# A change to a kernel

A Trainium2 kernel in raw Bass. Each change is traced through the code before it is run; then its result is given, and at the end why.

## The inputs

From the reference program:

~~~python
D_MODEL = 1024
BATCH = 1
SEQ = 256
DEPTH = 1
HEAD_DIM = 64
A_HEADS = 8
B_HEADS = 8
IDX_HEADS = 8
IDX_DIM = 64
DILATED_PATTERNS = ((128, 1), (512, 4), (2048, 16))
TOPK_MAX = 256
D_A = A_HEADS * HEAD_DIM
D_B = B_HEADS * HEAD_DIM
D_FF = ((8 * D_MODEL + 767) // 768) * 256
ROPE_THETA = 10000.0
RMS_EPS = 1e-6
BLOCK = 128
ATTN_SCALE = HEAD_DIM ** -0.5
IDX_SCALE = (IDX_DIM ** -0.5) * (IDX_HEADS ** -0.5)
IN_SPLITS = (D_A, D_A, D_A, D_B, HEAD_DIM, HEAD_DIM, IDX_HEADS * IDX_DIM, IDX_DIM, IDX_HEADS, D_MODEL, D_MODEL)
IN_OFFSETS = tuple(int(o) for o in np.cumsum(IN_SPLITS)[:-1])
D_IN = int(sum(IN_SPLITS))
MIX_WIDTH = D_MODEL
N_HEADS = (MIX_WIDTH // 2) // HEAD_DIM
N_KV_HEADS = 2
ATTN_WIDTH = N_HEADS * HEAD_DIM
KV_WIDTH = N_KV_HEADS * HEAD_DIM
CONV_CH = MIX_WIDTH - ATTN_WIDTH
CONV_GROUPS = CONV_CH // HEAD_DIM
CONV_W = 31
IN_WIDTH = ATTN_WIDTH + 2 * KV_WIDTH + 2 * CONV_CH
Q_BLOCK = 128
GRID_W = 64
ROPE_AXIS_DIM = HEAD_DIM // 2
def setup_inputs(seed=0):
    out = dict(first_inputs(seed))
    for name, value in second_inputs(seed + 1).items():
        if name != "x":
            out[name + "_2"] = value
    return out
def setup_inputs(seed=0):
    import zlib
    import numpy as np
    out = dict(_drawn_inputs(seed))
    spreads = {}
    factors = {'norm1_g_2': 3.384,
     'q_norm_g_2': 8.0,
     'k_norm_g_2': 8.0,
     'conv_b_2': 15.24,
     'conv_ln_g_2': 13.416,
     'conv_ln_b_2': 24.819,
     'norm2_g_2': 10.3,
     'final_g_2': 8.218}
    for name, (base, spread) in spreads.items():
        noise = np.random.default_rng([zlib.crc32(name.encode()), seed]).standard_normal(out[name].shape)
        drawn = base * np.exp(spread * noise) if base else spread * noise
        out[name] = __import__('jax').numpy.asarray(drawn.astype(out[name].dtype))
    for name, factor in factors.items():
        out[name] = (out[name] * factor).astype(out[name].dtype)
    return out
~~~

## The kernel

This version passes the check below. Parts that the changes do not touch are left out, as marked.

~~~python
from contextlib import ExitStack
import numpy as np
import concourse.bass as bass
from concourse import mybir
F32 = mybir.dt.float32
F32R = mybir.dt.float32r
U32 = mybir.dt.uint32
ALU = mybir.AluOpType
ACT = mybir.ActivationFunctionType
AX_X = mybir.AxisListType.X
P = 128
T = 256
TT = T // P
D = 1024
KD = D // P
HD = 64
NH = 8
FF = 2816
KF = FF // P
TOPK = 64
TAPS = 31
PAD = (TAPS - 1) // 2
POOL_TAPS = 17
PE_TAPS = 28
# ... lines 25 to 31 stand in the diff
ETOP = 16
NGATE = 2 * KD
CC = 4
EPS = 1e-6
NNORM = 6
TURNED = (0, 1, 3, 4)
SCALE = HD ** -0.5
IDX_SCALE = (HD ** -0.5) * (NH ** -0.5)
MASKED = -1e30
TAKEN = -3e38
GRAIN = 2048
POOL_CUTS = 4
RING = 3
GRANULES = (["qi0", "qi1", "small", "qb0", "qb1", "qa0", "qa1", "ka0", "ka1", "va0", "va1"]
            + [f"gate{f}" for f in range(NGATE // 2)] + [f"up{u}" for u in range(KD // 2)]
            + [f"wo{q}" for q in range(4)]
            + [f"{n}{j}" for j in range(KF // 2) for n in ("ffg", "ffu")] + [f"dn{j}" for j in range(KF // 2)]
            + ["conv0", "conv1", "kv", "q20", "q21", "conv2", "conv3"] + [f"wp{q}" for q in range(4)]
            + [f"wq{h}" for h in range(NH)])
NGRAN = len(GRANULES)
LATE = 5
WIDE = {"qi": 0, "qb": 0, "qa": 0, "ka": 0, "va": 0, "q2": 0, "wo": 0, "wp": 1}
def slot_source(n):
    name = GRANULES[n]
    kind, i = name[:-1], name[-1:]
    if kind not in WIDE:
        return None
    i, first = int(i), n - int(i)
    if WIDE[kind]:
        return first + 2 * (i % 2), i // 2
# ... lines 62 to 74 left out
C_ID, C_COS, C_SIN, C_ACOS, C_ASIN = 0, 128, 256, 384, 512
C_MEAN, C_IOTA, C_LOGC, C_CAUSAL = 640, 768, 784, 784 + 512
# ... lines 77 to 82 left out
    half = HD // 2
# ... lines 84 to 114 left out
    def plan(self, pool, name, bank=None):
# ... lines 116 to 121 left out
    def bank(self, name):
        return self.banks[self.at[name][0]]
# ... lines 124 to 161 left out
def plan_psum(ps):
    def norm(i, banks=None, beside=None):
        for half in range(2):
# ... lines 165 to 208 left out
    for half in range(2):
# ... lines 210 to 218 left out
        for half in range(2):
# ... lines 220 to 247 left out
    for t in range(TT):
        for half in range(2):
            ps.plan(None, ("mix", t, half), bank=(0, 1, 2, 5)[t * 2 + half])
def kernel_body(nc, x_in, stream, consts_in, params_in, norm_final, norm2_g, final_g,
                           peer_u, peer_v, out):
    with ExitStack() as ctx:
        def sb(name, shape, dt=F32):
            return ctx.enter_context(nc.sbuf_tensor(name, shape, dt))
        def sem(name):
            return ctx.enter_context(nc.semaphore(name))
# ... lines 258 to 289 left out
        u_cols = [m0 + i * D for i in range(2 * EARLY_U)] + [GRAIN + i * D for i in range(2 * (BATCHES - EARLY_U))]
        v_cols = [0, D] + [RING * GRAIN + i * D for i in range(2 * BATCHES - 4)] + [x0 + 4 * D, x0 + 5 * D]
        u_rows = [at(f"u_row{i}", col, [P, D]) for i, col in enumerate(u_cols)]
        v_rows = [at(f"v_row{i}", col, [P, D]) for i, col in enumerate(v_cols)]
        assert RING == 3 and RING * GRAIN + (2 * BATCHES - 4) * D <= m0
        assert r0 + 2048 + 128 + 256 <= x0
        X = at("residual", x0, [P, TT, D])
# ... lines 297 to 299 left out
        diag = at("diag", x0 + 2 * D, [P, ETOP, P])
# ... lines 301 to 303 left out
        hn = at("hn", x0 + 8 * D, [P, TT, D])
# ... lines 305 to 329 left out
        rstd = sb("rstd", [P, 2 * NNORM])
# ... lines 331 to 342 left out
        s_top = sb("s_top", [P, 2, ETOP])
        s_idx = sb("s_idx", [P, 2, ETOP], U32)
        c_top = sb("c_top", [P, 3, ETOP])
        c_pos = sb("c_pos", [P, ETOP], U32)
        c_digit = sb("c_digit", [P, 2, ETOP], U32)
        c_part = sb("c_part", [P, 2, ETOP])
        expert = sb("expert", [P, 3, ETOP], U32)
        c_scalars = sb("c_scalars", [P, 3, 3, 1])
        c_neg, c_sum, c_rs = (c_scalars[:, i] for i in range(3))
        c_exp = sb("c_exp", [P, 3, ETOP])
        dots = sb("dots", [P, ETOP])
        gelu = sb("gelu", [P, ETOP])
        mixw = sb("mixw", [P, ETOP])
        ident = consts[:, C_ID:C_ID + P]
# ... lines 357 to 360 left out
        final_gain = consts[:, C_LOGC:C_LOGC + D]
# ... lines 362 to 373 left out
        ps = Psum(banks, filled, emptied)
# ... lines 375 to 383 left out
        final_done = sem("final_gain_in")
# ... lines 385 to 405 left out
        act_step = sem("act_step")
        dve_step = sem("dve_step")
        head_sq_done = sem("head_sq_done")
        head_var_done = sem("head_var_done")
        head_root_done = sem("head_root_done")
        conv_sig = sem("conv_sig")
        conv_done = sem("conv_done")
        center_done = sem("center_done")
        root_diag_done = sem("root_diagonal_done")
        spread_done = sem("root_spread_done")
        ff_scaled = sem("gate_scaled")
        conv_scaled = sem("conv_scaled")
        columns_done = sem("norm_final_columns_in")
        square_done = sem("square_done")
        lvar_done = sem("lvar_done")
        lroot_done = sem("lroot_done")
        lnorm_done = sem("lnorm_done")
        pool_step = sem("pool_step")
        tap_diag_done = sem("tap_diag_done")
        gained = sem("gained")
        conv_high = sem("conv_high")
        conv_out = sem("conv_out")
        match_done = sem("match_done")
        first_query = sem("first_query_copied")
        first_experts = sem("first_half_of_experts")
        rstd_done = sem("token_rstd_done")
        u_free = sem("u_batches_free")
        v_free = sem("v_batches_free")
        u_in = [sem(f"u_in{m}") for m in range(BATCHES)]
        v_in = [sem(f"v_in{m}") for m in range(BATCHES)]
        experts_ready = sem("experts_ready")
        cexp_done = sem("cexp_done")
# ... lines 438 to 444 stand in the diff
        def tap_weight(tap, c):
            return params[:, G_TAP + c * TAPS + tap:G_TAP + c * TAPS + tap + 1]
        def first_tap(eng, acc, c):
            return eng.tensor_scalar(acc, conv_in[:, c, 0:T], tap_weight(0, c),
                                     params[:, G_CONV + c:G_CONV + c + 1], ALU.mult, ALU.add)
        def next_tap(eng, out_ap, acc, tap, c):
            return eng.scalar_tensor_tensor(out_ap, conv_in[:, c, tap:tap + T], tap_weight(tap, c), acc, ALU.mult, ALU.add)
        def rows_of(rows, m):
            return rows[2 * m:2 * m + 2]
        def was_read(eng, n):
            name = GRANULES[n]
            if name in READ_BY:
                ps.full(eng, READ_BY[name])
            else:
                eng.wait_ge(part_read, PARTIAL.index(name) + 1)
        block = ctx.enter_context(nc.Block())
        @block.sync
        def _(sp):
            def load(n):
                r, source = n % RING, slot_source(n)
                if source is None:
                    sp.dma_start(raw[r][:, :], stream[n]).then_inc(weight_in[r], 16)
                    return
                first, half = source
                sp.dma_start(raw[r][:, :].rearrange("p (g n) -> p g n", g=2),
                             stream[first:first + 2, :, half * D:(half + 1) * D].rearrange("g p n -> p g n")).then_inc(weight_in[r], 16)
            sp.dma_start(X[:, 0, :], x_in[0:P, :]).then_inc(x_in_done[0], 16)
            sp.dma_start(consts[:, 0:P], consts_in[:, 0:P]).then_inc(ident_done, 16)
            sp.dma_start(X[:, 1, :], x_in[P:2 * P, :]).then_inc(x_in_done[1], 16)
# ... lines 474 to 485 left out
            for t in range(TT):
                for half in range(2):
                    cols = slice(half * 512, (half + 1) * 512)
                    sp.wait_ge(fout_done, 2 * t + half + 1)
                    sp.dma_start(out[t * P:(t + 1) * P, cols], X[:, t, cols]).then_inc(out_done, 16)
            sp.wait_ge(out_done, 2 * 16 * TT)
        @block.tensor
        def _(pe):
            mm = nc.tensor.matmul
            parts_read = [0]
            def mm3(out_ap, left, right, first, last, resumed=False):
                mm(out_ap, left[0], right[0], start=first, stop=False, skip_group_check=resumed)
                mm(out_ap, left[0], right[1], start=False, stop=False, skip_group_check=resumed)
                return mm(out_ap, left[1], right[0], start=False, stop=last, skip_group_check=resumed)
# ... lines 500 to 521 left out
            everything = slice(None)
            def keep_warm(n, bank=y_bank):
                for _ in range(n):
                    mm(bank[:, 0:P], ident, ident, start=True, stop=True)
            def normed_turn(i):
                begin, between, end = BRIDGE[i]
                keep_warm(begin)
                for half in range(2):
                    for t in range(TT):
# ... lines 531 to 535 left out
                        for c in range(4):
                            k = 4 * half + c
                            ins = nc.tensor.transpose(bank[:, c * P:(c + 1) * P], xs[:, t, k * P:(k + 1) * P], ident)
                        ps.fill(ins, name)
                keep_warm(end, banks[0] if i == 3 else y_bank)
            def raw_turn(i, name, half, tiles=range(TT)):
                for t in tiles:
# ... lines 543 to 545 left out
                    for c in range(4):
                        k = 4 * half + c
                        ins = nc.tensor.transpose(bank[:, c * P:(c + 1) * P], X[:, t, k * P:(k + 1) * P], ident)
                    ps.fill(ins, norm_name)
            def spread_roots(n):
                pe.wait_ge(root_diag_done, n)
                for t in range(TT):
                    cols = slice(t * P, (t + 1) * P)
                    ins = mm(spread[:, cols], mean_w, root_diag[:, cols], start=True, stop=True)
# ... lines 555 to 563 left out
            def by_parts(name, ws, source, chunks, outs, first, last, between=None):
                def high_products(t):
                    for k, w in zip(chunks, ws[0]):
                        for x in source:
                            mm(outs[t], x[:, k, t * P:(t + 1) * P], w, start=first and k == chunks[0] and x is source[0], stop=False)
                def low_products(t):
                    for k, w in zip(chunks, ws[1]):
                        ins = mm(outs[t], source[0][:, k, t * P:(t + 1) * P], w, start=False, stop=last and k == chunks[-1])
# ... lines 572 to 608 left out
            def channels(bank, c, w, col, source, chunks, first=0, beside=False):
                for k in chunks:
                    ins = mm3(bank[:, c * T:(c + 1) * T], cut(w, everything, k - first, slice(col, col + P)),
# ... lines 612 to 626 left out
            def turn(source, name, n):
                bank = ps.start(pe, name)
                for c in range(n):
                    ins = nc.tensor.transpose(bank[:, c * P:(c + 1) * P], source(c), ident)
# ... lines 631 to 645 left out
            def index_unit(n):
# ... lines 647 to 649 left out
                for i, h in enumerate(heads):
                    rows = slice(HD * (h % 2), HD * (h % 2) + HD)
                    ins = mm(bank[:, i * nk:(i + 1) * nk], qT["qi"][rows, h // 2, t * P:(t + 1) * P],
# ... lines 653 to 665 left out
            def attention(kind, index, queries, key_of, value_of):
                todo = units(kind)
                for s in range(len(todo) + 2):
                    if s < len(todo):
# ... lines 670 to 674 left out
                        for i, h in enumerate(pair_of(j)):
                            rows = slice(HD * (h % 2), HD * (h % 2) + HD)
                            ins = mm(bank[:, i * nk:(i + 1) * nk], queries[rows, h // 2, t * P:(t + 1) * P],
# ... lines 678 to 689 left out
                    if s >= 2:
# ... lines 691 to 695 left out
                        for i, h in enumerate(pair_of(j)):
                            for kb in range(nb):
                                ins = mm(y_bank[:, h * HD:(h + 1) * HD], PT[:, (s - 2) % 2, (i * nb + kb) * P:(i * nb + kb + 1) * P],
# ... lines 699 to 704 left out
            def taps(steps):
                for i in steps:
# ... lines 707 to 710 left out
                    ins = mm(ps.bank(("taps",))[:, 0:T], tap_diag[i], conv_in[:, 3, TAPS - PE_TAPS + i:TAPS - PE_TAPS + i + T],
# ... lines 712 to 752 left out
            accs = [[ps.start(pe, ("down", t, half)) for half in range(2)] for t in range(TT)]
            for j in range(KF // 2):
                w = granule(f"dn{j}", 2)
                pe.wait_ge(ff_done, j + 1)
                for t, half in halves_in_order(None if j < KF // 2 - 1 else "last"):
                    if j == KF // 2 - 1 and (t, half) == (1, 1):
                        raw_turn(2, "down", 0)
                    for _ in range(1):
                        for i in range(2):
                            k = 2 * j + i
                            ins = mm3(accs[t][half][:, :], cut((ff_hi, ff_lo), everything, k, slice(t * P, (t + 1) * P)),
                                      cut(w, everything, i, slice(half * 512, (half + 1) * 512)), k == 0, k == KF - 1)
# ... lines 765 to 794 left out
            def mean_of_conv(_):
                bank = ps.start(pe, ("mean",))
                for c in range(CC):
                    if c % 2 == 0:
                        pe.wait_ge(conv_done, c // 2 + 1)
                    ins = mm(bank[:, 0:T], mean_w, conv_a[:, c, :], start=c == 0, stop=c == CC - 1)
# ... lines 801 to 807 left out
            for c in range(CC):
                if c % 2 == 0:
                    pe.wait_ge(square_done, c // 2 + 1)
                ins = mm(bank[:, 0:T], mean_w, conv_b[:, c, :], start=c == 0, stop=c == CC - 1)
# ... lines 812 to 823 left out
            def score_tile(bank, h, t, at):
                for i in range(2):
                    ins = mm(bank[:, at + i * NKEY:at + (i + 1) * NKEY], query[:, h % 2, i, t * P:(t + 1) * P], keysT[:, i, :],
                             start=True, stop=True)
                return ins
            def key_scores(h):
                if h == 0:
                    for t in range(TT):
                        pe.wait_ge(first_query, t + 1)
                        ps.fill(score_tile(ps.start(pe, ("match", 0, t)), 0, t, 0), ("match", 0, t))
                    return
                ps.copied(pe, ("query", h))
                bank = ps.start(pe, ("match", h), freed=(match_done, h - 1) if h >= 2 else (experts_ready, 1))
                for t in range(TT):
                    ins = score_tile(bank, h, t, 2 * t * NKEY)
                ps.fill(ins, ("match", h))
            for h in range(NH):
                pair(f"wq{h}", ("query", h), fresh=None if h else 3, turned=None if h else "out2")
                for m in scored_after(h):
                    key_scores(m)
            def add_rows(accs, m, rows):
                for i, row in enumerate(rows):
                    for half in range(2):
                        ins = mm(accs[half][:, :], diag[:, 2 * m + i, :], row[:, half * 512:(half + 1) * 512],
                                 start=False, stop=True, skip_group_check=True)
                return ins
            for t in range(TT):
                accs = [ps.start(pe, ("mix", t, half)) for half in range(2)]
                for half in range(2):
                    mm(accs[half][:, :], ident, X[:, t, half * 512:(half + 1) * 512], start=True, stop=True)
                with pe.Fori(t * NH, (t + 1) * NH - t, 1) as g:
                    for m in range(BATCHES):
                        pe.wait_ge(v_in[m], g * PAIR_IN + PAIR_IN)
                        if m % 2 == 0:
                            pe.wait_ge(diag_done, g * 4 + (m // 2 + 1))
# ... lines 859 to 876 stand in the diff
            steps = [0]
            def settle(ins):
                steps[0] += 1
                ins.then_inc(act_step, 1)
                act.wait_ge(act_step, steps[0])
            warmed = [0]
            def warm(function):
                activation(spare[:, warmed[0]:warmed[0] + 1], consts[:, C_IOTA + 1:C_IOTA + 2], function)
                warmed[0] += 1
            def column(buf, n):
                return buf[:, n:n + 1]
            def square(source, t, half, n):
                settle(activation(full[:, 2 * t + half, :], source, ACT.Square, accum_out=sumsq[:, half, n:n + 1]))
            def first_part(n):
                settle(activation(column(var, n), sumsq[:, 0, n:n + 1], ACT.Copy, scale=1.0 / D, bias=EPS))
            def root_of_sums(n):
                activation(column(root, n), sumsq[:, 1, n:n + 1], ACT.Sqrt, scale=1.0 / D,
                           bias=column(var, n)).then_inc(root_done, 1)
            def norm_sums(i, name=None, parts=None):
                if i and (parts is None or (0, 0) in parts):
                    warm(ACT.Sqrt)
                elif i == 0:
                    act.wait_ge(one_done, 1)
                    activation(little[:, 10:11], little[:, 9:10], ACT.Sqrt)
                for t, half in parts or halves_in_order(name):
                    if name is None:
                        act.wait_ge(x_in_done[t], 16)
                    else:
                        ps.copied(act, (name, t, half))
                    n = TT * i + t
                    square(X[:, t, half * 512:(half + 1) * 512], t, half, n)
# ... lines 908 to 913 left out
            def both_sums():
                warm(ACT.Sqrt)
                def of_residual(t, half):
                    first, second = TT * 2 + t, TT * 3 + t
                    ps.copied(act, ("down", t, half))
                    square(X[:, t, half * 512:(half + 1) * 512], t, half, first)
                    if half == 0:
                        first_part(first)
                        settle(activation(column(var, second), sumsq[:, 0, first:first + 1], ACT.Copy, scale=EPS / D, bias=EPS * EPS))
                    else:
                        settle(activation(column(var, second), sumsq[:, 1, first:first + 1], ACT.Identity, scale=EPS / D,
                                          bias=column(var, second)))
# ... lines 926 to 928 left out
                for t in range(TT):
                    first, second = TT * 2 + t, TT * 3 + t
                    of_residual(t, 1)
                    for half in range(2):
                        act.wait_ge(gained, 2 * t + half + 1)
                        square(hn[:, t, half * 512:(half + 1) * 512], t, half, second)
                        if half == 0:
                            settle(activation(column(var, second), sumsq[:, 0, second:second + 1], ACT.Identity, scale=1.0 / D,
                                              bias=column(var, second)))
                    root_of_sums(second)
                    settle(activation(head_scale[:, t:t + 1], sumsq[:, 1, second:second + 1], ACT.Identity, scale=1.0 / D,
                                      bias=column(var, second)))
# ... lines 941 to 1074 left out
            for n in range(2 * TT):
                t = n % TT
                name, cols = (("kv2", t), 2 * HD) if n < TT else (("q2", t), NH * HD)
# ... lines 1078 to 1082 left out
                activation(relu[:, n % 2, 0:cols], bank[:, 0:cols], ACT.Square, scale=column(rstd, TT * 3 + t)).then_inc(head_sq_done, 1)
                act.wait_ge(head_var_done, n + 1)
                nh = cols // HD
# ... lines 1086 to 1097 left out
            for half in range(2):
                act.wait_ge(center_done, half + 1)
                pair = slice(2 * half, 2 * half + 2)
# ... lines 1101 to 1114 left out
            act.dma_start(final_gain, final_g).then_inc(final_done, 16)
# ... lines 1116 to 1121 left out
            def copy_query(h):
# ... lines 1123 to 1125 left out
                if h == 0:
                    for t in range(TT):
                        cols = slice(t * P, (t + 1) * P)
                        ins = activation(query[:, 0, :, cols], bank[:, :].rearrange("p (w t) -> p w t", w=2)[:, :, cols], ACT.Copy)
# ... lines 1130 to 1135 left out
            def copy_match(h):
                if h == 0:
                    bank = ps.full(act, ("match", 0, 1))
                    act.wait_ge(rstd_done, TT)
                    activation(match[:, NH, :], bank[:, 0:2 * NKEY], ACT.Copy, scale=column(rstd, TT * 4 + 1)).then_inc(match_done, 1)
                    return
                bank = ps.full(act, ("match", h))
                for t in range(TT):
                    ins = activation(match[:, t * NH + h, :], bank[:, t * 2 * NKEY:(t + 1) * 2 * NKEY], ACT.Copy,
                                     scale=column(rstd, TT * 4 + t))
                ins.then_inc(match_done, 1 if h < NH - 1 else 1 + NH)
            for h in range(NH):
                prepare(f"wq{h}")
                copy_query(h)
                for m in scored_after(h):
                    copy_match(m)
            def expert_weights(g, b, first=False):
                act.wait_ge(experts_ready, g + 1)
                activation(c_exp[:, b, :], c_top[:, b, :], ACT.Exp, bias=c_neg[:, b, :], scale=column(rstd, TT * 4) if first else 1.0,
                           accum_out=c_sum[:, b, :]).then_inc(cexp_done, 1)
                act.wait_ge(u_free, g * BATCHES + 2 * BATCHES)
                activation(gelu[:, :], dots[:, :], ACT.Gelu_apprx_tanh).then_inc(gelu_done, 1)
                act.wait_ge(mixw_done, g + 1)
                for q in range(4):
                    if not first:
                        act.wait_ge(v_free, (g - 1) * BATCHES + (2 * q + 2))
                    for i in range(4 * q, 4 * q + 4):
                        ins = activation(diag[:, i, :], ident, ACT.Copy, scale=mixw[:, i:i + 1])
                    ins.then_inc(diag_done, 1)
            expert_weights(0, 0, first=True)
            with act.Fori(1, TT * NH, 3) as g0:
                for i in range(3):
                    expert_weights(g0 + i, (1 + i) % 3)
# ... lines 1169 to 1176 stand in the diff
        @block.vector
        def _(dve):
            v = nc.vector
            steps = [0]
            loop_step = dve.alloc_register("dve_loop_step")
            in_loop = [False]
            def settle(ins):
                steps[0] += 1
                ins.then_inc(dve_step, 1)
                if in_loop[0]:
                    dve.wait_ge(dve_step, loop_step)
                    dve.reg_add(loop_step, loop_step, 1)
                else:
                    dve.wait_ge(dve_step, steps[0])
            def column(buf, n):
                return buf[:, n:n + 1]
            def row(ap, n, width):
                return ap.unsqueeze(1).broadcast_to([P, n, width])
            def each(ap, n, width):
                return ap.unsqueeze(2).broadcast_to([P, n, width])
            def norm_scale(n, done):
                dve.wait_ge(root_done, done)
                settle(v.reciprocal(column(rstd, n), column(root, n)))
            def scaled_tokens(t, source, n):
                for half in range(2):
                    cols = slice(half * 512, (half + 1) * 512)
                    v.tensor_scalar(xs[:, t, cols], source[:, t, cols], column(rstd, n), None, ALU.mult).then_inc(normed, 1)
            def norm(i):
                for t in range(TT):
                    n = TT * TURNED[i] + t
                    norm_scale(n, n + 1)
                    scaled_tokens(t, X, n)
# ... lines 1209 to 1220 left out
            def low_of_norm(i, half, t):
                name = ("norm", i, t, half)
                where = (slice(None), slice(4 * half, 4 * half + 4), slice(t * P, (t + 1) * P))
# ... lines 1224 to 1232 left out
            def raw_norm(i, name, add):
                for part in ((0, 0), (1, 0), (0, 1)):
                    add(*part)
                for half in range(2):
                    if half:
                        add(1, 1)
# ... lines 1239 to 1242 left out
            def diagonal_of_roots(n):
                for t in range(TT):
                    ins = v.tensor_scalar(root_diag[:, t * P:(t + 1) * P], ident, column(rstd, n + t), float(CC * P), ALU.mult, ALU.mult)
# ... lines 1246 to 1251 left out
            def residual(name, then=None, parts=None):
                for t, half in parts or halves_in_order(name):
                    bank = ps.full(dve, (name, t, half))
                    part = X[:, t, half * 512:(half + 1) * 512]
                    ps.empty(v.tensor_tensor(part, part, bank[:, :], ALU.add), (name, t, half))
                    if then:
                        ps.copied(dve, (name, t, half))
                        then(t, slice(half * 512, (half + 1) * 512))
            def rope(source, heads, t, out_ap):
# ... lines 1261 to 1267 left out
                if out_ap.shape == (P, n):
                    return v.tensor_tensor(out_ap, source, b, ALU.add)
                return v.tensor_tensor(out_ap, row(source, 2, n), row(b, 2, n), ALU.add)
# ... lines 1271 to 1295 left out
            def index_sum(n):
# ... lines 1297 to 1299 left out
                for i, h in enumerate(heads):
# ... lines 1301 to 1303 left out
                    else:
                        ins = v.scalar_tensor_tensor(score[:, t, 0:nk], part, wi[:, t, h:h + 1], score[:, t, 0:nk],
                                                     ALU.mult, ALU.add)
# ... lines 1307 to 1315 left out
            for t in range(TT):
                nk = (t + 1) * P
                settle(v.scalar_tensor_tensor(score[:, t, 0:nk], score[:, t, 0:nk], IDX_SCALE, table(C_CAUSAL, t, T)[:, 0:nk],
                                              ALU.mult, ALU.add))
# ... lines 1320 to 1323 left out
            def select_mask(t):
                nk = (t + 1) * P
                settle(v.tensor_scalar(selected[:, t, 0:nk], score[:, t, 0:nk], TAKEN / 2, MASKED, ALU.is_gt, ALU.mult))
                settle(v.tensor_tensor(selected[:, t, 0:nk], selected[:, t, 0:nk], table(C_CAUSAL, t, T)[:, 0:nk], ALU.add))
# ... lines 1328 to 1332 left out
            def acc(c):
                return banks[TAP_BANK[c // 2]][:, (c % 2) * T:(c % 2 + 1) * T]
            def conv_taps(n):
                for tap, c in my_taps[:n]:
                    if tap == 0:
                        ins = first_tap(v, acc(c), c)
                    else:
                        dve.wait_ge(dve_step, at_step[c])
                        ins = next_tap(v, conv_a[:, c, :] if tap == TAPS - 1 else acc(c), acc(c), tap, c)
# ... lines 1342 to 1349 left out
            def attention(kind, index, bias):
                todo = units(kind)
                for s in range(len(todo)):
# ... lines 1353 to 1362 left out
                    else:
# ... lines 1364 to 1368 left out
                        ps.empty(v.scalar_tensor_tensor(scaled, bank[:, 0:2 * nk].rearrange("p (h n) -> p h n", h=2), SCALE,
                                                        row(bias(t)[:, 0:nk], 2, nk), ALU.mult, ALU.add), name)
# ... lines 1371 to 1390 left out
            def conv_end():
# ... lines 1392 to 1394 left out
                v.tensor_tensor(conv_a[:, 2, :], acc(2), conv_p[:, :], ALU.add)
                bank = ps.full(dve, ("taps",))
                settle(v.tensor_copy(conv_a[:, 3, :], acc(3)))
                ps.empty(v.tensor_tensor(conv_a[:, 3, :], conv_a[:, 3, :], bank[:, 0:T], ALU.add), ("taps",))
                ps.copied(dve, ("taps",))
                v.memset(flag[:, :], 0.0).then_inc(conv_done, 1)
            def low_of_y(kind, index, t):
                base = 4 if kind == "B" else 0
                where = (slice(None), slice(base, base + 4), slice(t * P, (t + 1) * P))
# ... lines 1404 to 1421 left out
            for c in range(KD):
# ... lines 1423 to 1428 left out
                v.tensor_tensor(bank[:, 0:T], bank[:, 0:T], other, ALU.add).then_inc(merged_sum, 1)
# ... lines 1430 to 1433 left out
            for t in range(TT):
                norm_scale(TT + t, TT + t + 1)
# ... lines 1436 to 1440 left out
            def low_of_ff(j):
                dve.wait_ge(ff_high, j + 1)
                part = (slice(None), slice(2 * j, 2 * j + 2))
# ... lines 1444 to 1469 left out
            for i in range(PE_TAPS):
                ins = v.tensor_scalar(tap_diag[i], ident, tap_weight(TAPS - PE_TAPS + i, 3), None, ALU.mult)
            ins.then_inc(tap_diag_done, 1)
            def add_down(t, half):
                bank = ps.full(dve, ("down", t, half))
                part = X[:, t, half * 512:(half + 1) * 512]
                ps.empty(v.scalar_tensor_tensor(part, bank[:, :], column(rstd, TT + t), part, ALU.mult, ALU.add), ("down", t, half))
            raw_norm(2, "down", add_down)
            dve.wait_ge(norm_final_done, 16)
            for t in range(TT):
                for half in range(2):
                    cols = slice(half * 512, (half + 1) * 512)
                    ps.copied(dve, ("down", t, half))
                    v.tensor_tensor(hn[:, t, cols], X[:, t, cols], gain2[:, cols], ALU.mult).then_inc(gained, 1)
            for t in range(TT):
                norm_scale(TT * 3 + t, TT * 2 + 2 * t + 1)
            diagonal_of_roots(TT * 3)
            dve.wait_ge(root_done, TT * 4)
            settle(v.reciprocal(rstd[:, TT * 2:TT * 3], root[:, TT * 2:TT * 3]))
            for t in range(TT):
                ins = v.tensor_scalar(X[:, t, :], hn[:, t, :], column(rstd, TT * 2 + t), None, ALU.mult)
            settle(ins)
            def head_norm(n, bank, heads):
                b = n % 2
                dve.wait_ge(head_sq_done, n + 1)
                settle(v.tensor_reduce(head_ss[:, b, 0:heads], relu[:, b, 0:heads * HD].rearrange("p (h w) -> p h w", w=HD), AX_X, ALU.add))
                v.tensor_scalar(head_var[:, b, 0:heads], head_ss[:, b, 0:heads], 1.0 / HD, EPS, ALU.mult, ALU.add).then_inc(head_var_done, 1)
# ... lines 1497 to 1529 left out
            for t in range(TT):
                bank = ps.full(dve, ("kv2", t))
                dve.wait_ge(head_sq_done, t + 1)
                v.tensor_scalar(v2[:, t, :], bank[:, 2 * HD:4 * HD], column(rstd, TT * 3 + t), None, ALU.mult)
# ... lines 1534 to 1539 left out
                v.tensor_tensor(rotated[:, 0, t, 0:2 * P].rearrange("p (h s w) -> p h s w", h=2, s=2), pair(a), pair(b),
                                ALU.add).then_inc(rotated_done, 1)
# ... lines 1542 to 1544 left out
            for t in range(TT):
# ... lines 1546 to 1550 left out
                v.tensor_tensor(rotated[:, 1, t, :], rotated[:, 1, t, :], tmp[:, 1, :], ALU.add).then_inc(rotated_done, 1)
# ... lines 1552 to 1570 left out
            ps.empty(v.tensor_scalar(rstd_c[:, 0, :], bank[:, 0:T], EPS, None, ALU.add), ("var",))
# ... lines 1572 to 1578 left out
            for half in range(2):
                dve.wait_ge(conv_high, half + 1)
                rows = slice(4 + 2 * half, 6 + 2 * half)
# ... lines 1582 to 1591 left out
            v.memset(flag[:, :], 0.0).then_inc(u_free, BATCHES)
            dve.wait_ge(u_free, BATCHES)
            dve.wait_ge(gain2_done, 16)
            for t in range(TT):
                n = TT * 4 + t
                dve.wait_ge(root_done, n + 1)
                v.reciprocal(column(rstd, n), column(root, n)).then_inc(rstd_done, 1)
# ... lines 1599 to 1601 left out
                settle(v.scalar_tensor_tensor(hn[:, 1, :] if t else hn_tile[:, :], X[:, t, :], column(rstd, n), gain3, ALU.mult, ALU.mult))
# ... lines 1603 to 1616 left out
            square = lambda ap: ap.rearrange("p (a b) -> p a b", a=ETOP)
            def choose_first():
                bank = ps.full(dve, ("match", 0, 0))
                sorted_top([(bank[:, w * NKEY:(w + 1) * NKEY], s_top[:, w, :], s_work[:, 1, w, :], s_idx[:, w, :]) for w in range(2)])
                settle(v.tensor_tensor(square(cand[:, 0, :]), each(s_top[:, 0, :], ETOP, ETOP), row(s_top[:, 1, :], ETOP, ETOP), ALU.add))
                hot = s_work[:, 0, :, :].rearrange("p w (a b) -> p w a b", b=ETOP)
                whole = [P, 2, 8, ETOP]
                for half in range(2):
                    cols = slice(8 * half, 8 * half + 8)
                    settle(v.max(c_top[:, 0, cols], cand[:, half, :]))
                    settle(v.max_index(c_pos[:, cols], c_top[:, 0, cols], cand[:, half, :]))
                    v.tensor_scalar(c_digit[:, 0, cols], c_pos[:, cols], 4, None, ALU.logical_shift_right)
                    settle(v.tensor_scalar(c_digit[:, 1, cols], c_pos[:, cols], 15, None, ALU.bitwise_and))
                    settle(v.tensor_tensor(hot, c_digit[:, :, cols].unsqueeze(3).broadcast_to(whole),
                                           iota.unsqueeze(1).unsqueeze(1).broadcast_to(whole), ALU.is_equal))
                    settle(v.tensor_tensor(hot, hot, s_idx[:, :, :].unsqueeze(2).broadcast_to(whole), ALU.mult))
                    settle(v.tensor_reduce(c_part[:, :, cols], hot, AX_X, ALU.add))
                    v.scalar_tensor_tensor(expert[:, 0, cols], c_part[:, 0, cols], float(NKEY), c_part[:, 1, cols], ALU.mult,
                                           ALU.add).then_inc(experts_ready if half else first_experts, 1)
                    if half == 0:
                        v.tensor_scalar(c_neg[:, 0, :], c_top[:, 0, 0:1], column(rstd, TT * 4), -1.0, ALU.mult, ALU.mult)
                        settle(v.match_replace(cand[:, 1, :], c_top[:, 0, 0:8], cand[:, 0, :], TAKEN))
                dve.wait_ge(experts_ready, 1)
            def choose(g, b):
# ... lines 1641 to 1643 left out
                settle(v.tensor_tensor(square(cand[:, 0, :]), each(s_top[:, 0, :], ETOP, ETOP), row(s_top[:, 1, :], ETOP, ETOP), ALU.add))
# ... lines 1645 to 1648 left out
                hot = cand[:, :, :].rearrange("p w (a b) -> p w a b", b=ETOP)
                whole = [P, 2, ETOP, ETOP]
# ... lines 1651 to 1653 left out
                settle(v.tensor_reduce(c_part[:, :, :], hot, AX_X, ALU.add))
                v.scalar_tensor_tensor(expert[:, b, :], c_part[:, 0, :], float(NKEY), c_part[:, 1, :], ALU.mult,
                                       ALU.add).then_inc(experts_ready, 1)
            def group(g, b, more=True):
                if more:
                    dve.wait_ge(v_free, g * BATCHES - BATCHES)
                    choose(g + 1, (b + 1) % 3)
                dot_products(g, range(BATCHES))
                weights(g, b)
            def dot_products(g, batches):
                for m in batches:
                    dve.wait_ge(u_in[m], g * PAIR_IN + PAIR_IN)
                    for i in range(2):
                        row_of_u = u_rows[2 * m + i][:, :]
                        ins = v.tensor_tensor_reduce(out=row_of_u, in0=row_of_u, in1=hn_tile[:, :], scale=1.0, scalar=0.0,
                                                     op0=ALU.mult, op1=ALU.add, accum_out=dots[:, 2 * m + i:2 * m + i + 1])
                    ins.then_inc(u_free, 1)
            def weights(g, b):
# ... lines 1672 to 1676 left out
                v.scalar_tensor_tensor(mixw[:, :], c_exp[:, b, :], c_rs[:, b, :], gelu[:, :], ALU.mult,
# ... lines 1678 to 1680 left out
                v.tensor_tensor(w_lo[n % RING][:, :], raw[n % RING][:, :], w_hi[n % RING][:, :].bitcast(F32),
                                ALU.subtract).then_inc(late_split_done, 1)
            choose_first()
            late_split(NGRAN - 5)
            late_split(NGRAN - 4)
            dve.wait_ge(match_done, 2)
            choose(1, 1)
            late_split(NGRAN - 3)
            late_split(NGRAN - 2)
            dot_products(0, range(0, 2))
            late_split(NGRAN - 1)
            dot_products(0, range(2, BATCHES))
            weights(0, 0)
            dot_products(1, range(0, 4))
            dve.wait_ge(match_done, TT * NH)
            choose(2, 2)
            dot_products(1, range(4, BATCHES))
            weights(1, 1)
            dve.reg_mov(loop_step, steps[0] + 1)
            in_loop[0], before = True, steps[0]
            with dve.Fori(0, TT, 1) as t:
                with dve.Fori(0, (NH - 2) // 3, 1) as q:
                    for i in range(3):
                        group(t * (NH - 2) + q * 3 + (2 + i), (2 + i) % 3)
                a_round = steps[0] - before
                settle(v.tensor_copy(hn_tile[:, :], hn[:, 1, :]))
            in_loop[0] = False
            steps[0] = before + TT * (a_round * ((NH - 2) // 3) + 1)
            for g in (TT * NH - 2, TT * NH - 1):
# ... lines 1710 to 1735 stand in the diff
                pool.wait_ge(high_done, n + 1)
                step = GRAIN // POOL_CUTS
                for i in range(POOL_CUTS):
                    cols = slice(i * step, (i + 1) * step)
                    ins = nc.gpsimd.tensor_tensor(w_lo[r][:, cols], raw[r][:, cols], w_hi[r][:, cols].bitcast(F32), ALU.subtract)
                ins.then_inc(split_done, 1)
            def low_parts(begin, end):
                rounds = (end - begin) // RING
                with pool.Fori(0, rounds, 1) as q:
                    for i in range(RING):
                        low_part(q * RING + (begin + i), (begin + i) % RING)
                for n in range(begin + rounds * RING, end):
                    low_part(n, n % RING)
            before = GRANULES.index("conv3") + 1
            low_parts(0, before)
            ps.copied(pool, ("conv", 2))
            done = 0
            for tap in range(TAPS - POOL_TAPS, TAPS):
                first = tap == TAPS - POOL_TAPS
                if not first:
                    pool.wait_ge(pool_step, done)
                nc.gpsimd.tensor_scalar(conv_p[:, :] if first else conv_m[:, :], conv_in[:, 2, tap:tap + T], tap_weight(tap, 2),
                                        None, ALU.mult).then_inc(pool_step, 1)
                done += 1
                if not first:
                    pool.wait_ge(pool_step, done)
                    nc.gpsimd.tensor_tensor(conv_p[:, :], conv_p[:, :], conv_m[:, :], ALU.add).then_inc(pool_step, 1)
                    done += 1
            low_parts(before, NGRAN - LATE)
# ... lines 1765 to 1771 left out
            def fetch_u(b, m, count):
                pool.wait_ge(u_free, count)
                gather(peer_u, u_rows, u_in, b, m)
            def fetch_v(b, m, count):
                pool.wait_ge(v_free, count)
                gather(peer_v, v_rows, v_in, b, m)
            def next_u(b, m):
                pool.wait_ge(u_free, u_count)
                pool.reg_add(u_count, u_count, 1)
                gather(peer_u, u_rows, u_in, b, m)
            def next_v(b, m):
                pool.wait_ge(v_free, v_count)
                pool.reg_add(v_count, v_count, 1)
                gather(peer_v, v_rows, v_in, b, m)
            for m in range(BATCHES):
                pool.wait_ge(first_experts if m < BATCHES // 2 else experts_ready, 1)
# ... lines 1788 to 1791 left out
            for m in range(BATCHES):
                fetch_u(1, m, BATCHES + m + 1)
            ps.full(pool, ("query", NH - 1))
            for m in range(BATCHES):
# ... lines 1796 to 1798 left out
            pool.reg_mov(u_count, 2 * BATCHES + 1)
            pool.reg_mov(v_count, 1)
            with pool.Fori(0, (TT * NH - 4) // 3, 1):
                for i in range(3):
                    pool.wait_ge(experts_ready, group_count)
                    pool.reg_add(group_count, group_count, 1)
                    for m in range(BATCHES):
                        next_u((2 + i) % 3, m)
                        next_v((1 + i) % 3, m)
            for g in (TT * NH - 2, TT * NH - 1):
                pool.wait_ge(experts_ready, g + 1)
                for m in range(BATCHES):
                    fetch_u(g % 3, m, g * BATCHES + m + 1)
                    fetch_v((g - 1) % 3, m, (g - 2) * BATCHES + m + 1)
            g = TT * NH - 1
            for m in range(BATCHES):
                pool.wait_ge(u_free, (g + 1) * BATCHES + m + 1)
                gather(peer_v, u_rows, u_in, g % 3, m, last_in if m == BATCHES - 1 else None)
# ... lines 1817 to 1819 left out
def kernel(**inputs):
# ... lines 1821 to 1843 left out
        both = [w_in2[:, at + c * P:at + (c + 1) * P] for at in (768, 1280)]
        granules[f"conv{c}"] = _blocks(np.concatenate(both, 1), T)[0]
    stream = np.stack([granules[n] for n in GRANULES])
    cols = lambda x: x.reshape(-1, P).T
    params = np.concatenate(
        [cols(a["norm_mix"]), cols(a["norm_ffn"]), cols(a["norm1_g_2"]), cols(a["norm2_g_2"]),
         np.broadcast_to(a["q_norm_g_2"], (P, HD)), np.broadcast_to(a["k_norm_g_2"], (P, HD)),
         a["conv_dw_2"][:, 0, :].T.reshape(CC, P, TAPS).transpose(1, 0, 2).reshape(P, CC * TAPS),
         cols(a["conv_b_2"]), cols(a["conv_ln_g_2"]), cols(a["conv_ln_b_2"]),
# ... lines 1853 to 1866 left out
~~~

## The check

Each version is built for the chip and then run in the instruction-level simulator with its race detector on. The run must end, and the outputs must be finite and agree with the reference within bounds. A version can fail by a data race, a semaphore race, a deadlock, NaN or inf, wrong values, a read of memory that it has not written, or a refusal by the build. The simulator fills memory that was never written with NaN and refuses most reads of bytes that still belong to an earlier tile.

## Change 1, to the kernel above

~~~diff
--- before.py
+++ after.py
@@ -25,7 +25,7 @@
 FIRST_TAPS = (1, 3)
 TAP_BANK = (2, 0)
 NKEY = 128
-SHARE = (2, 4, 6, 7)
+SHARE = (2, 4)
 BATCHES = 8
 EARLY_U = 6
 PAIR_IN = 2 * 16
@@ -438,7 +438,8 @@
         gelu_done = sem("gelu_done")
         mixw_done = sem("mixw_done")
         diag_done = sem("diag_done")
-        share_done = sem("share_done")
+        rows_added = sem("rows_added")
+        sum_done = sem("last_sum_done")
         last_in = sem("last_row_in")
         fout_done = sem("fout_done")
         out_done = sem("out_done")
@@ -859,18 +860,19 @@
                         add_rows(accs, m, rows_of(v_rows, m)).then_inc(v_free, 1)
             g = TT * NH - 1
             pe.wait_ge(diag_done, 4 * (g + 1))
-            for m in range(BATCHES - 1):
+            for m in range(BATCHES - 2):
                 if m not in SHARE:
                     pe.wait_ge(u_in[m], (g + 2) * PAIR_IN)
                     add_rows(accs, m, rows_of(u_rows, m))
+            pe.wait_ge(u_in[BATCHES - 2], (g + 2) * PAIR_IN)
+            for half in range(2):
+                ins = mm(accs[half][:, :], diag[:, ETOP - 4, :], u_rows[ETOP - 4][:, half * 512:(half + 1) * 512],
+                         start=False, stop=True, skip_group_check=True)
+                if half == 0:
+                    ins.then_inc(rows_added, 1)
             pe.wait_ge(last_in, 16)
-            for half in range(2):
-                cols = slice(half * 512, (half + 1) * 512)
-                mm(accs[half][:, :], diag[:, ETOP - 1, :], u_rows[ETOP - 1][:, cols], start=False, stop=True, skip_group_check=True)
-                if half == 0:
-                    pe.wait_ge(share_done, 1)
-                mm(accs[half][:, :], ident, hn[:, 0, cols], start=False, stop=True,
-                   skip_group_check=True).then_inc(v_free, BATCHES // 2)
+            mm(accs[1][:, :], diag[:, ETOP - 1, :], u_rows[ETOP - 1][:, 512:D], start=False, stop=True,
+               skip_group_check=True).then_inc(rows_added, 1)
         @block.scalar
         def _(act):
             activation = nc.scalar.activation
@@ -1169,8 +1171,11 @@
             warm(ACT.Sqrt)
             for t in range(TT):
                 for half in range(2):
-                    act.wait_ge(v_free, BATCHES * NH * (t + 1) - (BATCHES // 2 if t and half == 0 else 0))
-                    square(ps.bank(("mix", t, half))[:, :], t, half, TT * 5 + t)
+                    if t == 0:
+                        act.wait_ge(v_free, BATCHES * NH)
+                    else:
+                        act.wait_ge(sum_done, half + 1)
+                    square(X[:, 1, half * 512:(half + 1) * 512] if t else ps.bank(("mix", 0, half))[:, :], t, half, TT * 5 + t)
                     if half == 0:
                         first_part(TT * 5 + t)
                 root_of_sums(TT * 5 + t)
@@ -1710,26 +1715,42 @@
                 group(g, g % 3, more=g < TT * NH - 1)
             dve.wait_ge(mixw_done, TT * NH)
             acc = hn[:, 0, :]
+            def add_to_share(r):
+                settle(v.scalar_tensor_tensor(acc, u_rows[r][:, :], mixw[:, r:r + 1], acc, ALU.mult, ALU.add))
             for m in SHARE:
-                dve.wait_ge(u_in[m], TT * NH * PAIR_IN + (PAIR_IN if m < BATCHES - 1 else 16))
-                for i in range(2 if m < BATCHES - 1 else 1):
-                    w, row_of_v = mixw[:, 2 * m + i:2 * m + i + 1], u_rows[2 * m + i][:, :]
-                    if m == SHARE[0] and i == 0:
-                        ins = v.tensor_scalar(acc, row_of_v, w, None, ALU.mult)
-                    else:
-                        ins = v.scalar_tensor_tensor(acc, row_of_v, w, acc, ALU.mult, ALU.add)
-                    if m == SHARE[-1]:
-                        ins.then_inc(share_done, 1)
-                    else:
-                        settle(ins)
-            dve.wait_ge(final_done, 16)
-            for t in range(TT):
-                n = TT * 5 + t
-                norm_scale(n, n + 1)
-                for half in range(2):
-                    cols = slice(half * 512, (half + 1) * 512)
-                    v.scalar_tensor_tensor(X[:, t, cols], ps.bank(("mix", t, half))[:, :], column(rstd, n), final_gain[:, cols],
-                                           ALU.mult, ALU.mult).then_inc(fout_done, 1)
+                dve.wait_ge(u_in[m], TT * NH * PAIR_IN + PAIR_IN)
+                if m == SHARE[0]:
+                    settle(v.tensor_scalar(acc, u_rows[2 * m][:, :], mixw[:, 2 * m:2 * m + 1], None, ALU.mult))
+                else:
+                    add_to_share(2 * m)
+                add_to_share(2 * m + 1)
+                if m == SHARE[0]:
+                    dve.wait_ge(final_done, 16)
+                    norm_scale(TT * 5, TT * 5 + 1)
+                    for half in range(2):
+                        cols = slice(half * 512, (half + 1) * 512)
+                        v.scalar_tensor_tensor(X[:, 0, cols], ps.bank(("mix", 0, half))[:, :], column(rstd, TT * 5), final_gain[:, cols],
+                                               ALU.mult, ALU.mult).then_inc(fout_done, 1)
+            dve.wait_ge(u_in[BATCHES - 2], TT * NH * PAIR_IN + PAIR_IN)
+            add_to_share(ETOP - 3)
+            dve.wait_ge(u_in[BATCHES - 1], TT * NH * PAIR_IN + 16)
+            add_to_share(ETOP - 2)
+            banks_of_sum = [ps.bank(("mix", 1, half)) for half in range(2)]
+            dve.wait_ge(rows_added, 1)
+            settle(v.tensor_tensor(banks_of_sum[0][:, :], banks_of_sum[0][:, :], hn[:, 0, 0:512], ALU.add))
+            dve.wait_ge(last_in, 16)
+            v.scalar_tensor_tensor(X[:, 1, 0:512], u_rows[ETOP - 1][:, 0:512], mixw[:, ETOP - 1:ETOP], banks_of_sum[0][:, :],
+                                   ALU.mult, ALU.add).then_inc(sum_done, 1)
+            dve.wait_ge(rows_added, 2)
+            v.tensor_tensor(X[:, 1, 512:D], banks_of_sum[1][:, :], hn[:, 0, 512:D], ALU.add).then_inc(sum_done, 1)
+            for half in range(2):
+                cols = slice(half * 512, (half + 1) * 512)
+                dve.wait_ge(sum_done, half + 1)
+                settle(v.tensor_tensor(hn[:, 1, cols], X[:, 1, cols], final_gain[:, cols], ALU.mult))
+            norm_scale(TT * 5 + 1, TT * 5 + 2)
+            for half in range(2):
+                cols = slice(half * 512, (half + 1) * 512)
+                v.tensor_scalar(X[:, 1, cols], hn[:, 1, cols], column(rstd, TT * 5 + 1), None, ALU.mult).then_inc(fout_done, 1)
         @block.gpsimd
         def _(pool):
             def low_part(n, r):
~~~

### Trace

1. Hunks in order.
   - `SHARE` becomes `(2, 4)`.
   - `share_done` is replaced by `rows_added` and `sum_done`.
   - PE tail: plain batches run to m = 5, then row 12 in two halves, then row 15 for half 1 only. The last `v_free` increments and the `ident` × `hn[:, 0]` matmuls go.
   - ACT tail: for t = 1 the squares read `X[:, 1]` and wait on `sum_done`.
   - DVE tail: share rows, token tile 0's output moved earlier, a sum for tile 1 through mix banks 2 and 5, `X[:, 1]` and `hn[:, 1]`.

2. Is every row added exactly once, for both halves? PE takes m in 0..5 outside SHARE, so batches 0, 1, 3, 5: rows 0–3, 6, 7, 10, 11. It then takes row `ETOP - 4` = 12 for both halves. DVE takes rows 4, 5, 8, 9 from SHARE, `ETOP - 3` = 13 and `ETOP - 2` = 14. Row 15 goes to half 1 by `mm(accs[1]...)` and to half 0 by `v.scalar_tensor_tensor(X[:, 1, 0:512], u_rows[ETOP - 1]...)`. That makes 16 rows per half. The residual entered by `mm(accs[half], ident, X[:, t, ...], start=True)`. `diag[:, 12]` matches `2 * m + i` for m = 6, i = 0, and the `mixw` columns match the row numbers. The sum is complete.

3. Are the gathered rows present when read? With g = 15, PE waits `u_in[m]` at 17·32 = 544; DVE waits 16·32 + 32 = 544 for batches 2, 4, 6. For batch 7 DVE waits 512 + 16 = 528 before row 14, and both engines wait `last_in` at 16 before row 15. The body of `gather` is left out, but the removed code drew the same division: 16 on `u_in[7]` for its one shared row, and `last_in` for row 15. No count has changed. The final gathers wait for `u_free` up to 16·8 + 8 = 136; DVE supplies 8 from the memset and 8 per group for 16 groups, which is 136.

4. Do the removed `v_free` increments starve a wait? The loops give 64 for t = 0 and, over groups 8..14, 56 more: 120. ACT's diag waits peak at g = 15, q = 3: 14·8 + 8 = 120. Pool's `fetch_v` peaks at 13·8 + 8 = 112. DVE's `group` peaks at 15·8 − 8 = 112. ACT's new t = 0 wait is 64. The only printed wait above 120 was ACT's t = 1 wait, and it is gone. Lines 1817 to 1819 and 474 to 485 are left out and stay undecided.

5. Can the engines wait in a ring? DVE, after rows 4 and 5, waits for `root_done` at 11. ACT gives that after `expert_weights` for g = 15 and two squares of tile 0. Those need `u_free` 136, `mixw_done` 16 (both already produced by DVE) and `v_free` 120. PE reaches 120 from `v_in` and `diag_done`, without the DVE tail. ACT then waits for `sum_done` 1 and 2. DVE produces them after `rows_added` 1 and 2, for which PE needs only `diag_done` 64, `u_in` and `last_in`. DVE next waits for `root_done` 12, from ACT. The chain has no back edge; the removed PE wait on `share_done` even shortens it. `final_done` comes from an earlier ACT DMA.

6. Bank conflicts. The mix tiles use banks 0, 1 for t = 0 and 2, 5 for t = 1. DVE's earlier read of tile 0 falls while PE writes 2 and 5, and after ACT's squares of banks 0 and 1, since `root_of_sums` follows their settles. For bank 2, the increment sits on the half-0 matmul of row 12. Could a later PE write touch bank 2? After it come only half 1 of row 12 and `accs[1]` of row 15, both bank 5. The Trainium skill's TensorE page says matmuls complete in program order, so earlier bank-2 writes are done too. Bank 5 is read only after `rows_added` 2, carried by its last matmul. ACT reads no bank for t = 1. Nothing collides.

7. Could `rows_added` or `sum_done` be satisfied by the wrong increment? Each has one producing queue and two unit increments. PE's are in completion order. DVE's half-1 sum comes after half 0's; ACT's first wait at 1 needs half 0 to be the first finisher. Both are same-queue DVE instructions, and the Trainium skill's PSUM page calls that queue strict FIFO, while the Vector page says the next op does not start until the pipe empties unless it is not held. Half 0 reads SBUF first and bank 2; half 1 is of equal length and starts later, so it cannot overtake a FIFO datapath. The order holds.

8. DVE hazards. Does each dependent pair have a semaphore? Every update of `acc` is wrapped in `settle`. The bank-2 in-place add is settled before the row-15 op reads it. `X[:, 1, cols]` is read after `dve.wait_ge(sum_done, half + 1)`; `hn[:, 1, cols]` is settled before its last read. `norm_scale` settles its reciprocal. `steps[0]` was restored after the loop to `before + TT * (a_round * 2 + 1)`, so the absolute settle counts continue.

9. Who last used `X[:, 1]` and `hn[:, 1]`? PE read `X[:, 1]` at the start of t = 1, before the matmul behind `rows_added` 1. `hn[:, 1]` was last read by the settled `v.tensor_copy(hn_tile[:, :], hn[:, 1, :])`. ACT's squares of `X[:, 1]` finish before `root_done` 12, and the final `tensor_scalar` overwrites only after that. SP reads each quarter of X after `fout_done` 1..4, incremented in the order t = 0 halves, t = 1 halves. Tile 0's output DMA touches `X[:, 0]` only. `hn` spans x0 + 8D to x0 + 10D, clear of diag (x0 + 2D to x0 + 4D) and the last v rows (x0 + 4D to x0 + 6D). Aliases in the omitted layout lines cannot be checked.

10. Operands. `tensor_tensor` into bank 2 has one PSUM input and one SBUF input, fp32 output. The row-15 op has one PSUM input, an SBUF row and a `[P, 1]` scalar. This respects the one-PSUM-input limit of the PSUM page. `acc` rebinds a name that an earlier function used, after that function's calls. One semaphore is added net; the total cannot be formed from the printed lines.

11. Arithmetic of tile 1: squares are taken of the full sum in X, gain is multiplied into `hn[:, 1]`, then `rstd` column 11. This equals the former sum × rstd × gain.

12. Weighing: no fault found. The riskiest new access is DVE's in-place write of bank 2 while PE still accumulates; `ins.then_inc(rows_added, 1)` on the final half-0 matmul closes it. The forecast is that the version passes, with leftover risk in unseen aliasing and omitted waits.

Verdict before the run: it passes the check (chance of passing: 86 in 100).

### Result

The version passed the check. It also gave the right result on a Trainium2 chip.

## Why change 1 passed

A near version failed with a data race:

~~~text
PsumBankConflict: PSUM bank conflict (core 0): Activation READ(bank2) and the earlier DVE READ(bank2) both use PSUM bank 2, partitions 0-31, and nothing orders them: the earlier instruction is DVE instruction #1455 and engine Activation is only synchronized with DVE instructions through #1453.
Prior Instruction I-7071 : DVE TensorTensor wait:S[last_sum_done]>=1 out=[dt.float32@residual_109_set+1024:[[2048, 128], [1, 512]]] in=[dt.float32@bank2_set:[[512, 128], [1, 512]], dt.float32@consts_set+784:[[1808, 128], [1, 512]]] op=AluOpType.mult  update:S[dve_step]++1
[cut]
~~~

From that version to this one:

~~~diff
--- before.py
+++ after.py
@@ -1176,5 +1176,5 @@
                     else:
                         act.wait_ge(sum_done, half + 1)
-                    square(ps.bank(("mix", t, half))[:, :], t, half, TT * 5 + t)
+                    square(X[:, 1, half * 512:(half + 1) * 512] if t else ps.bank(("mix", 0, half))[:, :], t, half, TT * 5 + t)
                     if half == 0:
                         first_part(TT * 5 + t)
@@ -1740,16 +1740,16 @@
             settle(v.tensor_tensor(banks_of_sum[0][:, :], banks_of_sum[0][:, :], hn[:, 0, 0:512], ALU.add))
             dve.wait_ge(last_in, 16)
-            v.scalar_tensor_tensor(banks_of_sum[0][:, :], u_rows[ETOP - 1][:, 0:512], mixw[:, ETOP - 1:ETOP], banks_of_sum[0][:, :],
+            v.scalar_tensor_tensor(X[:, 1, 0:512], u_rows[ETOP - 1][:, 0:512], mixw[:, ETOP - 1:ETOP], banks_of_sum[0][:, :],
                                    ALU.mult, ALU.add).then_inc(sum_done, 1)
             dve.wait_ge(rows_added, 2)
-            v.tensor_tensor(banks_of_sum[1][:, :], banks_of_sum[1][:, :], hn[:, 0, 512:D], ALU.add).then_inc(sum_done, 1)
+            v.tensor_tensor(X[:, 1, 512:D], banks_of_sum[1][:, :], hn[:, 0, 512:D], ALU.add).then_inc(sum_done, 1)
             for half in range(2):
                 cols = slice(half * 512, (half + 1) * 512)
                 dve.wait_ge(sum_done, half + 1)
-                settle(v.tensor_tensor(X[:, 1, cols], banks_of_sum[half][:, :], final_gain[:, cols], ALU.mult))
+                settle(v.tensor_tensor(hn[:, 1, cols], X[:, 1, cols], final_gain[:, cols], ALU.mult))
             norm_scale(TT * 5 + 1, TT * 5 + 2)
             for half in range(2):
                 cols = slice(half * 512, (half + 1) * 512)
-                v.tensor_scalar(X[:, 1, cols], X[:, 1, cols], column(rstd, TT * 5 + 1), None, ALU.mult).then_inc(fout_done, 1)
+                v.tensor_scalar(X[:, 1, cols], hn[:, 1, cols], column(rstd, TT * 5 + 1), None, ALU.mult).then_inc(fout_done, 1)
         @block.gpsimd
         def _(pool):
~~~

The place most likely to break is mix bank 2 (and bank 5) of token tile 1, which PE, DVE and ACT would all want at the tail. The rule is the PSUM skill page's: two engines on one bank and quadrant at once collide, reads against reads included. The message applies that rule.

In the near version ACT squared `ps.bank(("mix", t, half))` after `sum_done` reached 1. DVE's gain product read the same bank after that same count: `wait:S[last_sum_done]>=1`, `bank2_set` times `consts_set+784`, into `residual_109_set+1024`. That is `X[:, 1, 0:512]` being written from bank 2 and `final_gain`. One increment released both readers and ordered neither against the other. ACT was synchronized only through #1453 and the product was #1455.

Here the row-15 operation reads bank 2 and writes the finished sum to `X[:, 1, 0:512]`; the half-1 sum goes to `X[:, 1, 512:D]`. Both later readers use X: `square(X[:, 1, ...] if t else ...)` and the gain product. They share SBUF reads only. The product goes to `hn[:, 1, cols]`, so it cannot overwrite X under ACT's squares; X is overwritten only after `norm_scale(TT * 5 + 1, TT * 5 + 2)`. PE's bank-2 writes end at the matmul carrying `rows_added` 1.

The trace in hindsight. One figure is false: step 4 lets DVE's `group` peak at 15·8 − 8 = 112, but that wait stands under `if more:`, which is false for g = 15, so it peaks at 14·8 − 8 = 104; the step's conclusion that 120 starves no printed wait still holds. Step 6 decided it: after the row-12 half-0 matmul only bank 5 is written by PE, and "ACT reads no bank for t = 1" is what the near version lacked. Step 9 closes the companion risk, the overwriting of X, through `root_done` 12. The other recounts agree: 544, 528, 136, 120, Pool's 112, and columns 10 and 11. Step 3 left the body of `gather` unseen, step 4 left open lines 1817 to 1819 and 474 to 485, step 9 the omitted layout and step 10 the semaphore total; the pass settles those doubts for the check, and the correct chip result is a further run of the same version. Step 7's equal-length argument for the order of the two `sum_done` increments was partly reasoned from timing.

To carry over. When a change lets two engines start on the same increment, check whether both then touch one PSUM bank, even if both only read; a finished sum copied once to SBUF can be read by both, provided the next overwrite waits for the slower reader.
